# Hybrid transformer block: bidirectional mLSTM, windowed attention, modulated norms, gated feed-forward

A Trainium2 kernel in Tile, and a series of changes to it. Each change is traced through the code, then its result is given.

The kernel first accumulates two sections of the modulation vector on TensorE while the weight rows stream in, and turns them into the columns `scol` and `hcol`. Row tiles of 128 tokens, the first two already during that accumulation, pass through `prep_a` (load, mean square, root, scaling), `prep_t` (transpose into PSUM), `prep_m` and `prep_b` (modulation and a split into high and low F32R parts), and `slab` multiplies those parts with split weights. Gates, a recurrence in two directions, banded attention, an output projection and a gated feed-forward follow. Scratch tiles share the tags `r0` to `r15` of pool `R`, and PSUM tiles share tags such as `mm`, `tp` and `gx` with fixed slot counts. Tracked reads and writes order the engines, and `tc.keep_in_program_order` and `tc.issue_after` pin chosen instructions further.

## The inputs

The reference program's inputs, by name, type and shape:

~~~text
x: float32 [1, 1024, 1024]
c: float32 [1, 1024]
ctx: float32 [1, 256, 1024]
c_ctx: float32 [1024]
w_ada: float32 [1, 1024, 6144]
b_ada: float32 [1, 6144]
g_pre_mix: float32 [1, 1024]
w_in: float32 [1, 1024, 2320]
w_conv_qk: float32 [1, 3, 512]
b_gates: float32 [1, 16]
attn_sink: float32 [1, 8]
g_mlstm_out: float32 [1, 512]
w_out: float32 [1, 1024, 1024]
g_post_mix: float32 [1, 1024]
g_pre_ffn: float32 [1, 1024]
w_ffn_in: float32 [1, 1024, 5632]
w_ffn_out: float32 [1, 2816, 1024]
g_post_ffn: float32 [1, 1024]
~~~

## The kernel

This version passes the check below. Parts that the changes do not touch are left out, as marked.

~~~python
from contextlib import ExitStack
import numpy as np
import concourse.bacc as bacc
import concourse.bass as bass
import concourse.tile as tile
from concourse import mybir
from concourse.bass_utils import run_bass_kernel_spmd
F32 = mybir.dt.float32
F32R = mybir.dt.float32r
AF = mybir.ActivationFunctionType
ALU = mybir.AluOpType
PSUM = bass.MemoryType.PSUM
ADD, SUB, MUL, MAX, MIN = ALU.add, ALU.subtract, ALU.mult, ALU.max, ALU.min
P = 128
D = 1024
KT = D // P
S = 1024
NT = S // P
L = 256
NC_ = L // P
H = 2816
HT = H // P
EPS = 1e-6
NEG = -1.0e30
PW = 642
TILES = ["mk0", "mk1", "ak", "mq0", "mq1", "aq0", "aq1", "aq2", "aq3", "mo0", "mo1", "mo2", "mo3"]
CID, CUP, CLO, CSEL, CIND = 0, 128, 256, 384, 512
NCONST = 576
VSIL, VCONV, VGML, VBADA, VGPM, VGPF = 0, 16, 28, 32, 64, 72
NVEC = 80
PLAN_ML = "T0 A0 A1 A2 A3 T1 T2 T3 M0 M1 T4 V0 N0 M2 M3 M4 O z V1 w s N1 x"
PLAN = "T0 A0 A1 A2 A3 T1 T2 T3 N0 M0 T4 M1 M2 N1 M3 M4 O z l"
PLAN13 = "T0 A0 A1 A2 A3 m T1 T2 P0 T3 N0 M0 T4 M1 P1 M2 N1 M3 P2 M4 O P3 l"
WLOADS = {8: (0, 1), 9: (2,), 10: (3,), 11: (4,), 12: (5, 6), 13: (7,)}
def body(tc, x, ctx, vecs, bcv, bada, gqm, gqf, wada, ws1, ws2, wt, wout, wfi, wfo,
         const, cosc, sinc, out):
    nc = tc.nc
    pe, act, dve, pool = nc.tensor, nc.scalar, nc.vector, nc.gpsimd
    dma = nc.sync.dma_start
    def open_pool(name, bufs=1, side="left", space=None):
        kw = dict(name=name, bufs=bufs, reuse_waits="tile")
        if space is not None:
            kw["space"] = space
        else:
            kw["side"] = side
        p = tc.tile_pool(**kw)
        return p, p.__enter__()
    def close(p):
        p[0].__exit__(None, None, None)
    def split(hi, lo, raw):
        act.copy(hi, raw)
        dve.tensor_tensor(lo, raw, hi.bitcast(F32), SUB)
    def load_split(hi, lo, src, raw):
        r = dma(raw, src)
        split(hi, lo, raw)
        return r
    def mm3(ps, a, b, first, last, more=False):
        kw = dict(skip_group_check=more)
        pe.matmul(ps, a[0], b[0], start=first, stop=False, **kw)
        pe.matmul(ps, a[0], b[1], start=False, stop=False, **kw)
        pe.matmul(ps, a[1], b[0], start=False, stop=last, **kw)
    def bcast(ap_row, n=P):
        return ap_row.broadcast_to([n, ap_row.shape[-1]])
    def hcast(t, n=4, w=P):
        return t.rearrange("p (h o) -> p h o", o=1).broadcast_to([t.shape[0], n, w])
    cp = open_pool("const")
    c = cp[1]
    cst = c.tile([P, NCONST], F32, name="cst")
    vec = c.tile([P, NVEC], F32, name="vec")
    bcr = c.tile([P, 24], F32, name="bcr")
    epst = c.tile([P, 1], F32, name="epst")
    one = c.tile([P, 1], F32, name="one")
    ones = c.tile([P, P], F32, name="ones")
    mF = c.tile([P, P], F32, name="mF")
    mB = c.tile([P, P], F32, name="mB")
    csil = c.tile([P, KT, 2], F32, name="csil")
    st = c.tile([P, 64], F32, name="st")
    scol = c.tile([P, 2, KT], F32, name="scol")
    hcol = c.tile([P, 2, KT], F32, name="hcol")
    sfc = c.tile([P, KT], F32, name="sfc")
    hfc = c.tile([P, KT], F32, name="hfc")
    c.tile([P, 32], F32, name="pad")
    dma(vec, vecs)
    pool.memset(epst, EPS)
    pool.memset(one, 1.0)
    pool.memset(ones, 1.0)
    ident = cst[:, CID:CID + P]
    up, lw = cst[:, CUP:CUP + P], cst[:, CLO:CLO + P]
    sel, ind = cst[:, CSEL:CSEL + P], cst[:, CIND:CIND + 64]
    act.activation(csil, vec[:, VSIL:VSIL + 16].rearrange("p (k t) -> p k t", t=2), AF.Silu)
    tc.keep_in_program_order(act.activation(st[:, 63:64], epst, AF.Sqrt))
    convw = vec[:, VCONV:VCONV + 12].rearrange("p (i t) -> p i t", t=3)
    def bcol(i):
        return vec[:, VBADA + 8 * i:VBADA + 8 * i + 8]
    gtm_d = tc.dram_tile([1, D], F32, name="gtm_d")
    rp = open_pool("R")
    def R(k, name, shape, dt=F32):
        t = rp[1].tile([P, 1152 if k < 4 else 1024], dt, name=name, tag=f"r{k}")
        n = int(np.prod(shape))
        v = t[:, 0:n]
        if len(shape) == 2:
            v = v.rearrange("p (a b) -> p a b", b=shape[1])
        elif len(shape) == 3:
            v = v.rearrange("p (a b c) -> p a b c", b=shape[1], c=shape[2])
        elif len(shape) == 4:
            v = v.rearrange("p (a b c d) -> p a b c d", b=shape[1], c=shape[2], d=shape[3])
        return v
    vp = open_pool("V")
    V = vp[1].tile([P, NT, 4, 129], F32, name="V")
    Vc = vp[1].tile([P, NC_, 4, 129], F32, name="Vc")
    vp[1].tile([P, 88], F32, name="padv")
    av2 = vp[1].tile([P, NT + NC_, 4, 64], F32R, name="av2")
    G = vp[1].tile([P, 4, 16, 4], F32, name="G")
    pool.memset(V[:, :, :, 128:129], 1.0)
    pool.memset(G, 0.0)
    psA = open_pool("psA", space=PSUM)
    pa = psA[1]
    htp = open_pool("hT", side="right")
    hh = [htp[1].tile([P, 4, S], F32R, name=f"hh{i}") for i in range(2)]
    hl = [htp[1].tile([P, 4, S], F32R, name=f"hl{i}") for i in range(2)]
    ch, cl = [], []
    gp = open_pool("gcol")
    ucol = gp[1].tile([P, P], F32, name="ucol")
    emcol = gp[1].tile([P, P], F32, name="emcol")
    wkcol = gp[1].tile([P, P], F32, name="wkcol")
    decb = gp[1].tile([P, 128], F32, name="decb")[:, 0:64]
# ... lines 127 to 130 left out
    w1h = [q1.tile([P, 4, 384], F32R, name=f"w1h{i}")[:, :, 0:272] for i in range(2)]
    w1l = [q1.tile([P, 4, 384], F32R, name=f"w1l{i}")[:, :, 0:272] for i in range(2)]
    q1.tile([P, 64], F32, name="padw")
    cs4 = q1.tile([P, KT, 4], F32R, name="cs4")
    cz4 = q1.tile([P, KT, 4], F32, name="cz4")
    split(cs4[:, :, 0:2], cs4[:, :, 2:4], csil)
    pool.memset(cz4, 0.0)
    dve.tensor_copy(cz4[:, :, 0:2], csil)
    def w2_tile(part, i, name):
        return q1.tile([P, 4 * 384], F32R, name=name, tag=f"w2{part}{i}")
    xts, hraw, xd = {}, {}, {}
    def rms_r(dst, ss):
        act.activation(dst, ss, AF.Sqrt, bias=epst, scale=1.0 / D)
        dve.reciprocal(dst, dst)
    def prep_a2(i):
        tc.keep_in_program_order(act.activation(xts[i], xts[i], AF.Copy, scale=st[:, 10 + i:11 + i]))
    def prep_a(i, parts=(0, 1)):
        j = i - NT
        xt = xts[i] = R(4 + i % 4, f"xt{i}", (D,))
        xd[i] = dma(xt, x[i * P:(i + 1) * P] if i < NT else ctx[j * P:(j + 1) * P])
        hraw[i] = R((2, 3)[i] if i < 2 else (12, 13, 8, 9, 10, 11)[i % 6], f"hraw{i}", (KT, P))
        sq = act.activation(hraw[i].rearrange("p a b -> p (a b)"), xt, AF.Square, accum_out=st[:, i:i + 1])
        if i > 1:
            tc.keep_in_program_order(sq)
        if 1 not in parts:
            tc.keep_in_program_order(act.activation(st[:, 10 + i:11 + i], st[:, i:i + 1], AF.Sqrt, bias=epst, scale=1.0 / D))
            return
        rms_r(st[:, 10 + i:11 + i], st[:, i:i + 1])
        pool.tensor_scalar(xt, xt, st[:, 10 + i:11 + i], 1.0, MUL, MUL)
    pts = {}
    def prep_t(i, keep=False):
        xt = xts.pop(i)
        pts[i] = []
        for b in range(2):
            pt = pa.tile([P, 4, P], F32, name="pt", tag="tp" if i else "mm", bufs=2 if i else 4)
            for k in range(4):
                kk = 4 * b + k
                t = pe.transpose(pt[:, k, :], xt[:, kk * P:(kk + 1) * P], ident)
                if keep and not kk:
                    tc.keep_in_program_order(t)
            pts[i].append(pt)
    raw2 = {}
    def prep_m(i):
        if i not in pts:
            prep_t(i)
        rw = hraw.pop(i)
        raw2[i] = [rw[:, 4 * b:4 * b + 4] for b in range(2)]
        for b in range(2):
            r = dve.tensor_tensor(raw2[i][b], pts[i][b], hcast(scol[:, i // NT, 4 * b:4 * b + 4]), MUL)
            if i == 1:
                tc.keep_in_program_order(r)
    def prep_b(i):
        if i not in raw2:
            prep_m(i)
        q, j = (0, i) if i < NT else (1, i - NT)
        hs, ls = (hh, hl) if i < NT else (ch, cl)
        tok = slice(j * P, (j + 1) * P)
        raws_ = raw2.pop(i)
        for b in (1, 0) if i == 0 else range(2):
            r = (dve if i < 2 else pool).tensor_tensor(raws_[b], raws_[b], hcast(hcol[:, q, 4 * b:4 * b + 4]), ADD)
            if i < 2:
                tc.keep_in_program_order(r)
            if i == 0 and b:
                w1_split(1, (1,))
        if i == 0:
            r2 = st[:, 12:13]
            tc.keep_in_program_order(dve.reciprocal(r2, r2))
        for b in range(2):
            h_ = hs[b][:, :, tok]
            if i + b == 0:
                for k in range(4):
                    act.activation(h_[:, k], pts[i][b][:, k], AF.Identity, scale=scol[:, q, k:k + 1],
                                   bias=hcol[:, q, k:k + 1])
            else:
                tc.keep_in_program_order(act.copy(h_, raws_[b]))
            r = dve.tensor_tensor(ls[b][:, :, tok], raws_[b], h_.bitcast(F32), SUB)
            if i == 0:
                tc.keep_in_program_order(r)
        if i == 0:
            prep_a2(2)
    def slab_load(hi, lo, src, n, k0):
        for k in (0, 2):
            load_split(hi[:, k:k + 2], lo[:, k:k + 2], src[:, k:k + 2], R((14, 15)[k // 2], f"wr{n}_{k0}{k}", (2, n)))
    w1r = {}
    def w1_load(i):
        w1r[i] = R(i, f"wr1_{i}", (4, 272))
        return dma(w1r[i], ws1[:, i]).ins
    def w1_split(i, part=None):
        if part is None or 0 in part:
            for k in (0, 2):
                r = act.copy(w1h[i][:, k:k + 2], w1r[i][:, k:k + 2])
                if part:
                    tc.keep_in_program_order(r)
        for k in (0, 1) if part is None else part:
            sl = slice(2 * k, 2 * k + 2)
            r = dve.tensor_tensor(w1l[i][:, sl], w1r[i][:, sl], w1h[i][:, sl].bitcast(F32), SUB)
            if part:
                tc.keep_in_program_order(r)
    PLAIN = {1: (0, 2, 4), 0: (0, 3, 7)}
    last, nsp, late = None, 0, []
    for sec in (1, 0):
        pr = [pa.tile([4, 512], F32, name=f"pr{sec}{i}", tag="mm", bufs=4) for i in range(2)]
        for kt in range(KT):
            w = R(8 + kt, f"wa{sec}_{kt}", (D,))
            with tc.issue_after(last) if last is not None else ExitStack():
                last = dma(w, wada[kt * P:(kt + 1) * P, sec * D:(sec + 1) * D]).ins
            if kt in PLAIN[sec]:
                ops = ((cz4, w),)
            else:
# ... lines 240 to 243 left out
            ops = [(kt, *o) for o in ops]
            if (sec, kt) == (0, KT - 2):
                late = ops[1:]
                ops = ops[:1]
            if (sec, kt) == (0, KT - 1):
                ops += late
            for n, (k, a, b) in enumerate(ops):
                for i in range(2):
                    r = pe.matmul(pr[i], a[:, k, :], b[:, i * 512:(i + 1) * 512], start=kt == 0 and n == 0,
                                  stop=kt == KT - 1 and n == len(ops) - 1)
                    if late:
                        tc.keep_in_program_order(r)
            if (sec, kt) == (1, 0):
                with tc.issue_after(last):
                    dma(cst, const)
                    last = dma(bcr, bcast(bcv)).ins
                dve.tensor_scalar(mF, up, -1.0, -NEG, ADD, MUL)
                dve.tensor_scalar(mB, lw, -1.0, -NEG, ADD, MUL)
            if (sec, kt) == (0, 1):
                for i in range(2):
                    with tc.issue_after(last):
                        prep_a(i)
                        last = xd[i].ins
                prep_t(0)
            if (sec, kt) in ((0, 3), (0, 7)):
                with tc.issue_after(last):
                    last = w1_load(kt // 7)
                if kt == 3:
                    w1_split(0)
            if (sec, kt) == (0, 6):
                prep_t(1, True)
                prep_m(0)
                prep_m(1)
        r4 = Vc.rearrange("p n h v -> p (n h v)")[0:4, 0:D]
        act.copy(r4[:, 0:512], pr[0])
        dve.tensor_copy(r4[:, 512:D], pr[1])
        if sec == 0:
            w1_split(1, (0,))
            with tc.issue_after(last):
                prep_a(2, (0,))
        pc_ = pa.tile([P, KT, 4], F32, name="pcol", tag="gx", bufs=2)
        for kt in range(KT):
            pe.transpose(pc_[:, kt, :], r4[:, kt * P:(kt + 1) * P], ident[0:4, 0:4])
        for q in range(2):
            t = (hcol, scol)[sec][:, q]
            if sec:
                dve.scalar_tensor_tensor(t, pc_[:, :, q], 1.0, bcol(1), ADD, ADD)
                dve.tensor_tensor(t, pc_[:, :, 2 + q], t, ADD)
                dve.tensor_tensor(t, t, vec[:, VGPM:VGPM + 8], MUL)
            else:
                for b in (bcol(0), t):
                    tc.keep_in_program_order(dve.tensor_tensor(t, pc_[:, :, q if b is not t else 2 + q], b, ADD))
    pool.memset(Vc[:, :, :, 128:129], 1.0)
    ch += [R(i, f"ch{i}", (4, L), F32R) for i in range(2)]
    cl += [R(2 + i, f"cl{i}", (4, L), F32R) for i in range(2)]
    def hop(i, kt):
        b, k = kt // 4, kt % 4
        if i < NT:
            sl = slice(i * P, (i + 1) * P)
            return hh[b][:, k, sl], hl[b][:, k, sl]
        sl = slice((i - NT) * P, (i - NT + 1) * P)
        return ch[b][:, k, sl], cl[b][:, k, sl]
    def slab(i, n, wh, wl):
        ps = pa.tile([P, 512], F32, name="slab", tag="mm", bufs=4)
        if i == 0 and n == 272:
            for kt in range(KT):
                b, k = kt // 4, kt % 4
                for w in (wh, wl):
                    pe.matmul(ps[:, :n], hop(i, kt)[0], w[b][:, k], start=kt == 0 and w is wh, stop=False)
            for kt in range(KT):
                b, k = kt // 4, kt % 4
# ... lines 315 to 320 left out
    def vrow(i):
        return V[:, i] if i < NT else Vc[:, i - NT]
    def s1(i):
        ps = slab(i, 272, w1h, w1l)
        sf = i + 2 if i < NT else i - NT
        sb = 9 - i if i < NT else 1 - (i - NT)
        dve.tensor_tensor(G[:, 0:2, sf, :], ps[:, 0:8].rearrange("p (k h) -> p k h", h=4),
                          bcr[:, 0:8].rearrange("p (k h) -> p k h", h=4), ADD)
        dve.tensor_tensor(G[:, 2:4, sb, :], ps[:, 8:16].rearrange("p (k h) -> p k h", h=4),
                          bcr[:, 8:16].rearrange("p (k h) -> p k h", h=4), ADD)
        split(av2[:, i, 0::3], av2[:, i, 1:3], ps[:, 16:144].rearrange("p (g v) -> p g v", v=64))
        act.copy(vrow(i)[:, 0, 0:128], ps[:, 144:272])
    NI = NT + NC_
    NFILL = 3
    w2h, w2l, s2ps = [], [], {}
    def s2(i, bs=(0, 1)):
        if 0 in bs:
            s2ps[i] = pa.tile([P, 512], F32, name="slab", tag="mm", bufs=4)
        for b in bs:
            for k in range(4):
                mm3(s2ps[i][:, :384], hop(i, 4 * b + k), (w2h[b][:, k], w2l[b][:, k]), 4 * b + k == 0, 4 * b + k == 7)
        if 1 in bs:
            act.copy(vrow(i)[:, 1:4, 0:128], s2ps.pop(i)[:, 0:384].rearrange("p (h v) -> p h v", v=128))
    prep_b(0)
    prep_b(1)
    with tc.issue_after(xd[2].ins):
        prep_a(3)
    for i in range(NI):
        if i + 4 < NI:
            prep_a(i + 4)
        if i == 0:
            s1(i)
            prep_t(2, True)
        if i + 2 < NI:
            prep_b(i + 2)
        if i:
            s1(i)
        if i in (1, 2):
            b = i - 1
            w2h.append(w2_tile("h", b, f"w2h_{b}").rearrange("p (k n) -> p k n", k=4))
            w2l.append(w2_tile("l", b, f"w2l_{b}").rearrange("p (k n) -> p k n", k=4))
            with tc.issue_after(xd[i + 4].ins):
                for k in (0, 2):
                    raw = R(14 + k // 2, f"wr384_{k}", (2, 384))
                    dma(raw, ws2[:, b, k:k + 2])
                    tc.keep_in_program_order(act.copy(w2h[b][:, k:k + 2], raw))
                    dve.tensor_tensor(w2l[b][:, k:k + 2], raw, w2h[b][:, k:k + 2].bitcast(F32), SUB)
        if 3 <= i < 3 + 2 * NFILL:
            s2((i - 3) // 2, ((i - 3) % 2,))
    def gates():
# ... lines 371 to 379 left out
        act.activation(tm, tm, AF.Exp)
        act.activation(tm, tm, AF.Ln, bias=one)
        for d in range(2):
            f = G[:, 2 * d + 1].rearrange("p s h -> p (s h)")
            dve.scalar_tensor_tensor(lf[:, d * 64:d * 64 + 64], f, 0.0, tm[:, d * 64:d * 64 + 64], MIN, SUB)
        pg = pa.tile([P, 2, P], F32, name="pg", tag="gx", bufs=2)
        for d in range(2):
            r = slice(d * 64, d * 64 + 64)
            pe.matmul(pg[r, 0, :], lf[:, r], lw if d else up, start=True, stop=True)
            pe.matmul(pg[r, 1, :], G[:, 2 * d].rearrange("p s h -> p (s h)"), ident, start=True, stop=True)
        dve.tensor_copy(b, pg[:, 0, :])
        dve.tensor_tensor(u, pg[:, 1, :], b, SUB)
        dve.tensor_tensor_scan(cm[0:64], u[0:64], u[0:64], NEG, MAX, MAX)
        for i in range(2):
            pool.memset(v[i][64:128, 128:192], NEG)
        src = v[0]
        dve.tensor_copy(src[64:128, 0:128], u[64:128])
# ... lines 397 to 404 left out
        pr = pa.tile([1, 2, P], F32, name="pr", tag="gx", bufs=2)
        for i in range(2):
            pe.matmul(pr[0:1, i], bl[:, i:i + 1], ident, start=True, stop=True)
        pool.memset(mr, 0.0)
        dve.tensor_copy(rr.rearrange("p i d s h -> p i (d s h)"), pr)
        for d in range(2):
            for h in range(4):
                dve.tensor_tensor_scan(mr[:, d, 1:11, h], rr[:, 1, d, 0:10, h], rr[:, 0, d, 0:10, h], 0.0, MAX, ADD)
        pm = pa.tile([P, 1], F32, name="pm", tag="gx", bufs=2)
        pe.matmul(pm, mr.rearrange("p d s h -> p (d s h)"), one[0:1, 0:1], start=True, stop=True)
        mc, c1, dc = m[:, 0:1], m[:, 1:2], m[:, 2:3]
        dve.tensor_copy(mc, pm)
        dve.scalar_tensor_tensor(c1, mc, bl[:, 1:2], bl[:, 0:1], MAX, ADD)
        dve.tensor_tensor(c1, bl[:, 0:1], c1, SUB)
        act.activation(dc, c1, AF.Exp, bias=mc)
        win, amb, uc, di = lf, v[1][:, 0:P], tm, v[0][:, 0:64]
        dve.tensor_scalar(aa, cm, mc, -1.0, MAX, MUL)
        dve.tensor_tensor(amb, aa, b, SUB)
        act.activation(win, aa, AF.Exp, bias=mc)
        dve.tensor_scalar(uc, u, c1, None, ADD)
        dma(a_d, aa)
        dma(w_d, win)
        pt = pa.tile([P, 3, P], F32, name="pgt", tag="gx", bufs=2)
# ... lines 428 to 431 left out
        act.activation(wkcol, pt[:, 2], AF.Exp)
        dve.tensor_scalar(di, ind, dc, None, MUL)
        pd = pa.tile([P, 64], F32, name="pd", tag="gx", bufs=2)
        pe.matmul(pd, sel, di, start=True, stop=True)
        dve.tensor_copy(decb, pd)
    def rows_of(n, d):
        s_ = n + 2 if d == 0 else 9 - n
        return s_, d * 64 + s_ * 4
    w_dr = [tc.dram_tile([P, 2 * 4 * P], F32, name=f"w_dr{n}") for n in range(NT)]
    q_dr = tc.dram_tile([2, 2, P, S], F32, name="q_dr")
    def ml_weights(n):
        wt_ = R((6, 7, 8, 15, 12)[n % 5], f"w{n}", (2, 4, P))
        for d in range(2):
# ... lines 445 to 447 left out
            for h in range(4):
                dve.scalar_tensor_tensor(w[:, h], w[:, h], ucol[:, r0 + h:r0 + h + 1], mB if d else mF, ADD, ADD)
            act.activation(w, w, AF.Exp)
        dma(w_dr[n], wt_.rearrange("p d h t -> p (d h t)"))
# ... lines 452 to 460 left out
    k2 = [akp[1].tile([P, S + L], F32R, name=f"k2_{g}") for g in range(2)]
    c1t = [akp[1].tile([P, 2, 129], F32, name=f"c1t{d}") for d in range(2)]
    akp[1].tile([P, 112], F32, name="pada")
# ... lines 464 to 469 left out
    cost = q2.tile([P, S], F32, name="cost")
    sint = q2.tile([P, S], F32, name="sint")
# ... lines 472 to 475 left out
    def T(i, name):
        return q2.tile([P, S], F32, name=name, tag=f"s{i}")
    twd, tws = {}, {}
    def tload(j):
        wh = R(9 + j % 2, f"th{j}", (KT, P), F32R)
        wl = R(11 + j % 2, f"tl{j}", (KT, P), F32R)
        with tc.issue_after(xd[NI - 1].ins):
            twd[j] = load_split(wh, wl, wt[j], R(13 + j % 2, f"tw{j}", (KT, P)))
        tws[j] = wh, wl
    def tproj(j, with_ctx):
        wh, wl = tws.pop(j)
        ps = [pa.tile([P, 512], F32, name=f"t{j}_{i}", tag="mm", bufs=4) for i in range(2)]
        if with_ctx:
            ps.append(pa.tile([P, 4, P], F32, name=f"tc{j}", tag="tp", bufs=2).rearrange("p a b -> p (a b)"))
# ... lines 490 to 502 left out
    def conv(ps, w, dsts, scale):
        for seg, d in enumerate(dsts):
            n = L if seg else S
            rw = q2.tile([P, S + 2], F32, name="cr", tag="cr")
            pool.memset(rw[:, 0:1], 0.0)
            pool.memset(rw[:, n + 1:n + 2], 0.0)
            if seg:
                act.copy(rw[:, 1:1 + L], ps[2][:, :L])
# ... lines 511 to 513 left out
            t = R(15, "ct", (S,))[:, :n]
            dve.tensor_scalar(t, rw[:, 0:n], w[:, 0:1], None, MUL)
            dve.scalar_tensor_tensor(t, rw[:, 1:n + 1], w[:, 1:2], t, MUL, ADD)
            dve.scalar_tensor_tensor(t, rw[:, 2:n + 2], w[:, 2:3], t, MUL, ADD)
            act.activation(d, t, AF.Silu)
            if scale != 1.0:
                pool.tensor_scalar(d, d, scale, 1.0, MUL, MUL)
    shuf = [(i + 16) % 32 for i in range(32)]
    def rope(ps, dst, scale):
        a = q2.tile([P, S + 2], F32, name="ra", tag="cr")
        b = R(15, "rb", (S,))
        for i in range(2):
            sl = slice(i * 512, (i + 1) * 512)
            act.activation(a[:, sl], ps[i], AF.Copy, scale=scale)
            dve.scalar_tensor_tensor(dst[:, sl], ps[i], scale, cost[:, sl], MUL, MUL)
        dve.stream_shuffle(b, a[:, 0:S], shuf)
        pool.tensor_tensor(b, b, sint, MUL)
        dve.tensor_tensor(dst, dst, b, ADD)
    acc = {}
    def ada_rest(sec, j):
        a = acc[sec] = T(2, f"acc{sec}")
        pool.memset(a, 0.0)
        with tc.issue_after(twd[j].ins):
            if sec == 2:
                dma(a[0:1, :], bada[:, sec * D:(sec + 1) * D])
            for kt in range(KT):
                t = T((1, 3)[kt % 2], f"wb{sec}_{kt}")
                dma(t, wada[kt * P:(kt + 1) * P, sec * D:(sec + 1) * D])
                dve.scalar_tensor_tensor(a, t, csil[:, kt, 0:1], a, MUL, ADD)
    def ada_rest2(sec):
        a = acc[sec]
        if sec == 2:
            gr = T(1, "gr")[0:1]
            dma(gr, gqm)
            for i in range(2):
                sl = slice(i * 512, (i + 1) * 512)
                ps = pa.tile([1, 512], F32, name=f"ar{sec}{i}", tag="gx", bufs=2)
                pe.matmul(ps, ones[:, 0:1], a[:, sl], start=True, stop=True)
                dve.tensor_tensor(gr[:, sl], ps, gr[:, sl], MUL)
            dma(gtm_d, gr)
            return
        ps = pa.tile([P, KT], F32, name=f"ar{sec}", tag="gx", bufs=2)
        for kt in range(KT):
            pe.matmul(ps[:, kt:kt + 1], a[:, kt * P:(kt + 1) * P], one, start=True, stop=True)
        if sec == 3:
            dve.tensor_tensor(hfc, ps, bcol(2), ADD)
        else:
            dve.scalar_tensor_tensor(sfc, ps, 1.0, bcol(3), ADD, ADD)
            dve.tensor_tensor(sfc, sfc, vec[:, VGPF:VGPF + 8], MUL)
    cst_ = {}
    def mk_cols(j, d, s_):
        if s_ < 2:
            e = s_ if d == 0 else 1 - s_
            return mkc[:, j, e * P:(e + 1) * P]
        n = s_ - 2 if d == 0 else 9 - s_
        return mk[j][:, n * P:(n + 1) * P]
    def v_of(d, s_):
        if s_ < 2:
            return Vc[:, s_ if d == 0 else 1 - s_]
        return V[:, s_ - 2 if d == 0 else 9 - s_]
    def state(d, s_):
        return c1t[d] if s_ == 1 else cst_[(s_ - 2) // 2][:, (s_ - 2) % 2, d]
    def state_step(d, s_):
        r0 = d * 64 + s_ * 4
        vr = v_of(d, s_)
        pk = pa.tile([P, 4, 64], F32, name="pk", tag="tp", bufs=2)
# ... lines 580 to 583 left out
        pu = pa.tile([P, 2, 129], F32, name="pu", tag="gx", bufs=2)
        for h in range(4):
            j, hb = h // 2, h % 2
            pe.matmul(pu[hb * 64:hb * 64 + 64, j, :], kp[:, h, :], vr[:, h, :], start=True, stop=True)
        new = state(d, s_ + 1)
        if s_ == 0:
            dve.tensor_copy(new, pu)
        else:
            old = state(d, s_)
            for j in range(2):
                k_ = d * 32 + s_ * 2 + j
                dve.scalar_tensor_tensor(new[:, j], old[:, j], decb[:, k_:k_ + 1], pu[:, j], MUL, ADD)
    items = [(n, g) for n in range(NT) for g in range(2)]
    NIT = len(items)
    qhl, prs, wo = {}, {}, {}
    def q_load(i):
        n, g = items[i]
        qhl[i] = [qq.tile([P, 4, P], F32R, name=f"q{p}", tag=f"q{p}", bufs=3) for p in "hl"]
        for t, src in zip(qhl[i], aq_d):
            for d in range(2):
                dma(t[64 * d:64 * d + 64].bitcast(F32), src[4 * g:4 * g + 4, :, n * P:(n + 1) * P].rearrange("h d t -> d h t"))
    def ml_queries(d, j):
        t = qpp[1].tile([P, NT, P], F32, name=f"qb{d}{j}", tag="qb", bufs=2)
# ... lines 607 to 610 left out
        for m in range(NT):
            n = 7 - m if d else m
            pool.tensor_tensor(t[:, m], t[:, m], mq[j][:, n * P:(n + 1) * P], MUL)
        dma(q_dr[d, j], t.rearrange("p m t -> p (m t)"))
    rest = {"ak": 4, "mq1": 3, "aq1": 2}
    rest2 = {"mq1": 4, "aq1": 3, "aq3": 2}
    tload(0)
    for j, name in enumerate(TILES):
# ... lines 619 to 628 left out
        elif name == "ak":
            kr, ks = R(6, "kr", (S,)), R(7, "ks", (S,))
            rope(ps, kr, 1.0)
            kc = q2.tile([P, S + 2], F32, name="kc", tag="cr")
            act.copy(kc[:, 0:L], ps[2][:, :L])
            th = T(0, "kth")
            for a, b, w, dst in ((kr, ks, S, slice(0, S)), (kc[:, 0:L], kc[:, L:2 * L], L, slice(S, S + L))):
# ... lines 636 to 638 left out
                for g in range(2):
                    act.copy(k2[g][0:64, dst], (b if g else a)[0:64])
                    lo = (a if g else b)[64:P]
                    act.copy(t.bitcast(F32R), lo)
                    dve.tensor_tensor(k2[g][64:P, dst], lo, t, SUB)
        elif name.startswith("aq"):
            t = T(0, f"aq{i}")
# ... lines 646 to 651 left out
        else:
            t = R(14 if i == 3 else 15, "so", (S,))
            for k in range(2):
                act.activation(t[:, k * 512:(k + 1) * 512], ps[k], AF.Sigmoid)
            dve.tensor_scalar(t, t, vec[:, VGML + i:VGML + 1 + i], None, MUL)
            dma(so_d[i], t)
        if name in rest:
            ada_rest(rest[name], j + 1)
        if name == "aq3":
# ... lines 661 to 665 left out
            mask = qq.tile([P, 9, P], F32, name="mask")
# ... lines 667 to 688 left out
    mixt = mixp[1].tile([P, NT, 8, P], F32, name="mix")
# ... lines 690 to 692 left out
    for x_ in "hl":
        qa.tile([P, 4, P], F32R, name=f"t{x_}_", tag=f"pt{x_}", bufs=3)
    qa.tile([P, 80], F32, name="padq")
    for x_, n in (("pt", 3), ("po", 1)):
        pb.tile([P, 4, P], F32, name=x_, tag=x_, bufs=n)
    def bank():
        return pb.tile([P, 4, P], F32, name="pt", tag="pt", bufs=3)
    def two_banks():
        return [t.rearrange("p a b -> p (a b)") for t in (bank(), pb.tile([P, 4, P], F32, name="po", tag="po", bufs=1))]
# ... lines 702 to 712 left out
    def ml_scores(n):
        cols = slice(n * P, (n + 1) * P)
        wt_ = wts[n]
        pS = pb.tile([P, 1024], F32, name="s", tag="s", bufs=2)
# ... lines 717 to 725 left out
    def ml_values(n, d):
# ... lines 727 to 739 left out
        dn = qa.tile([P, 2, 2], F32, name="dn", tag="dn", bufs=4)
# ... lines 741 to 752 left out
    def ml_norm(n):
        hs = hss[n][0]
        sq = qa.tile([P, 4], F32, name="sq", tag="sq", bufs=2)
        for h in range(4):
            junk = qa.tile([P, P], mybir.dt.bfloat16, name="junk", tag="junk")
# ... lines 758 to 761 left out
    def ml_out(n):
        hs, so = hss.pop(n)
        pt = bank()
        for h in range(4):
            pe.transpose(pt[:, h, :], hs[:, h, :], ident)
        dve.tensor_tensor(mix[n][:, 4:8, :], pt, so, MUL)
    def wout_load(j):
        h, l = R(2 * j, f"woh{j}", (D,), F32R), R(2 * j + 1, f"wol{j}", (D,), F32R)
        raw = R(2 * j + 2, f"wor{j}", (D,)) if j < 7 else V.rearrange("p n h v -> p (n h v)")[:, 0:D]
        dma(raw, wout[j])
        act.copy(h, raw)
        pool.tensor_tensor(l, raw, h.bitcast(F32), SUB)
        wo[j] = h, l
    def blocks(n):
        kb0, kb1 = max(n - 1, 0), min(n + 1, NT - 1)
        return kb0, kb1, kb1 - kb0 + 1
    class Soft:
        def __init__(self, i):
            self.i = i
            self.n, self.g = items[i]
            self.pr = prs[i] = qa.tile([P, 4, PW], F32, name="pr_", tag="pr", bufs=3)
            sm = qa.tile([P, 2, 4], F32, name="sm", tag="sm", bufs=3)
            self.mn, self.l = sm[:, 0], sm[:, 1]
            pool.tensor_copy(self.pr[:, :, 0:1], nsk[:, 4 * self.g:4 * self.g + 4].rearrange("p (h o) -> p h o", o=1))
        def scores(self, h):
# ... lines 787 to 792 left out
            ps = pb.tile([P, 1024], F32, name="s", tag="s", bufs=2)
# ... lines 794 to 810 left out
    class Values:
        def __init__(self, i):
# ... lines 813 to 816 left out
            self.po = pb.tile([P, 4, P], F32, name="po", tag="po", bufs=1)
            self.p = {}
        def tr(self, t):
# ... lines 820 to 822 left out
            th = qa.tile([P, 4, P], F32R, name="th_", tag="pth", bufs=3)
            tl = qa.tile([P, 4, P], F32R, name="tl_", tag="ptl", bufs=3)
            split(th, tl, pt)
            self.p[t] = th, tl
        def mm(self, t):
            vt = self.kb0 + t if t < self.nb else NT + t - self.nb
            v2 = av2[:, vt, 2 * self.g:2 * self.g + 2].rearrange("p a v -> p (a v)")
            th, tl = self.p.pop(t)
            pe.matmul(self.po, v2, th, start=t == 0, stop=False)
            pe.matmul(self.po, v2, tl, start=False, stop=t == self.nt - 1)
        def out(self):
            g = self.g
            rg, ot = slice(g * 64, g * 64 + 64), slice(64 - g * 64, P - g * 64)
            o2 = qa.tile([P, 4, P], F32, name="o2", tag="o2", bufs=1)
            act.copy(o2[rg], self.po[ot])
            dve.tensor_tensor(mix[self.n][rg, 0:4, :], self.po[rg], o2[rg], ADD)
# ... lines 839 to 850 left out
    def msplit(n, hf):
        h, l = (qq.tile([P, 4, P], F32R, name=f"m{x_}{hf}", tag=f"q{x_}", bufs=3) for x_ in "hl")
        split(h, l, mix[n][:, 4 * hf:4 * hf + 4, :])
        mhl[n, hf] = h, l
# ... lines 855 to 862 left out
    for i in range(NIT):
# ... lines 864 to 869 left out
        for k in (PLAN_ML if i < NT else PLAN13 if i == NIT - 3 else PLAN).split():
# ... lines 871 to 894 left out
            elif op == "m":
                msplit(0, 0)
                ops_[0] = pb.tile([P, 1024], F32, name="op", tag="s", bufs=2)
# ... lines 898 to 901 left out
    def mm_t(b, *ts):
        for t in ts:
            b.mm(t)
# ... lines 905 to 932 left out
    bh = {x: [h2p[1].tile([P, 4, 512], F32R, name=f"b{x}{p}", tag=f"b{x}{p}") for p in "hl"] for x in ("11", "21", "22")}
# ... lines 934 to 938 left out
    NJ = HT // 2
# ... lines 940 to 943 left out
    def sub(out, a, b):
        dve.tensor_tensor(out, a, b, SUB)
    def add(out, a, b):
        dve.tensor_tensor(out, a, b, ADD)
    wops, raws, xts2, hx = {}, {}, {}, {}
    def wload(p):
        raws[p] = prp[1].tile([P, 2, KT, P], F32, name=f"wr{p}", tag="wr", bufs=2)
        for h in range(2):
            dma(raws[p][:, h], wfi[hid[p], h])
    def wgate(p, raw):
        w = prp[1].tile([P, 2, KT, P], F32R, name=f"wg{p}", tag="wg", bufs=3)
        split(w[:, 0], w[:, 1], raw)
        wops[p] = {"11": w[:, :, 0:4], "12": w[:, :, 4:8]}
    def wq4(p):
        r = raws[p]
        return r[:, 0, 0:4], r[:, 0, 4:8], r[:, 1, 0:4], r[:, 1, 4:8]
# ... lines 960 to 969 left out
    def xload(n):
        t = xts2[n] = qc.tile([P, D], F32, name="xt2", tag="xt2", bufs=3)
        dma(t, x[n * P:(n + 1) * P])
    def mixsplit(n, hf):
        h = prp[1].tile([P, 4, P], F32R, name="mh", tag="mh", bufs=2)
        l = prp[1].tile([P, 4, P], F32R, name="ml", tag="mlo", bufs=2)
        split(h, l, mix[n][:, 4 * hf:4 * hf + 4, :])
        mhl[n, hf] = h, l
    def ocol(n):
        return [st[:, 20 + 4 * n + i:21 + 4 * n + i] for i in range(4)]
    def opost1(n):
        ss, r1, _, _ = ocol(n)
        t = hx[n] = qc.tile([P, D], F32, name="t2", tag="tmp", bufs=2)
        act.activation(t, ops_[n], AF.Square, accum_out=ss)
        rms_r(r1, ss)
        dve.scalar_tensor_tensor(t, ops_[n], r1, GTm, MUL, MUL)
        add(xts2[n], xts2[n], t)
    def opost2(n):
        _, _, s2, r2 = ocol(n)
        act.activation(hx[n], xts2[n], AF.Square, accum_out=s2)
        rms_r(r2, s2)
        act.activation(hx[n], xts2[n], AF.Copy, scale=r2)
    def xstore(n):
        dma(x1_d[n * P:(n + 1) * P], xts2[n])
    def otr(n):
        for b in range(2):
            pt = hx[n, b] = bank()
            for k in range(4):
                kk = 4 * b + k
                pe.transpose(pt[:, k, :], hx[n][:, kk * P:(kk + 1) * P], ident)
    def omod(n, both=False):
        for kk in range(KT):
            s_, b_ = sfc[:, kk:kk + 1], hfc[:, kk:kk + 1]
            if both and kk > 3:
                dve.tensor_scalar(mix[n][:, kk], hx[n, 1][:, kk - 4], s_, b_, MUL, ADD)
            else:
                act.activation(mix[n][:, kk], hx[n, kk // 4][:, kk % 4], AF.Identity, scale=s_, bias=b_)
    def bsplit(n, b):
        half, i = n // 4, n % 4
        o = bh[f"{b + 1}{half + 1}"]
        tok = slice(i * P, (i + 1) * P)
        split(o[0][:, :, tok], o[1][:, :, tok], mix[n][:, 4 * b:4 * b + 4])
# ... lines 1012 to 1019 left out
    def tsums_last(step):
        q11, q12, q22 = mix[3][:, 0:4], mix[7][:, 0:4], mix[7][:, 4:8]
        if step == 0:
            hx["T1"] = t = prp[1].tile([P, 4, P], F32, name="t1x", tag="mlo", bufs=2)
# ... lines 1024 to 1027 left out
    def tsum4(i):
        q2, q21 = mix[i][:, 0:4], mix[i][:, 4:8]
        sub(q21, q21, q2)
    def h2parts(n, step):
        if n < 4:
            bsplit(n, step)
        elif step == 0:
            bsplit(n, 1)
        else:
            tsums(n - 4)
    def mm_fi(ps, w, b, first):
        for k in range(4):
            mm3(ps, (w[:, 0, k], w[:, 1, k]), b[k], first and k == 0, k == 3, more=not first)
    def bop(x):
        return [(bh[x][0][:, k], bh[x][1][:, k]) for k in range(4)]
    xv, zb, tm_ = {}, {}, {}
    def fi1(p):
        if p == 2:
            xv[p] = two_banks()
        else:
            t = pb.tile([P, D], F32, name=f"xv{p}", tag="s", bufs=2)
            xv[p] = [t[:, 0:512], t[:, 512:D]]
        mm_fi(xv[p][0], wops[p]["11"], bop("11"), True)
    def fi2(p):
        mm_fi(xv[p][1], wops[p]["12"], bop("21"), True)
    th = {}
    TSRC = {"T2": (8, 0, 0), "T1": (12, 4, 0), "T3": (0, 4, 4), "T4": (4, 0, 4)}
# ... lines 1055 to 1067 left out
    def tsp(x, i0, i1, parts="hl"):
        for kp in range(2):
            tsplit(x, kp, i0, i1, parts)
    def top(x):
        return [(th[x, k // 2][0][:, k % 2], th[x, k // 2][1][:, k % 2]) for k in range(4)]
    mixsplit(1, 1)
    xload(0)
    GTm = qc.tile([P, D], F32, name="GTm")
# ... lines 1076 to 1079 left out
    for n in range(1, NT):
        ops_[n] = pb.tile([P, D], F32, name="op", tag="s", bufs=2)
# ... lines 1082 to 1093 left out
        if n == 5:
            g2 = qc.tile([P, KT, P], F32, name="g2", tag="xt2", bufs=3)
# ... lines 1096 to 1124 left out
    es0 = prp[1].tile([P, 512], F32, name="es0", tag="mh", bufs=2)
# ... lines 1126 to 1138 left out
    def wop(p, x, parts="hl"):
        if x not in wops[p]:
            wops[p][x] = qw.tile([P, 2, 4, P], F32R, name=f"w{x}_{p}", tag=f"w{x}", bufs=2 if x == "22" else 1)
# ... lines 1142 to 1146 left out
    def tmp(p, x):
        tm_[p, x] = prp[1].tile([P, 512], F32, name=f"e{x}{p}", tag="mh" if x == "s" else "mlo", bufs=2)
        return tm_[p, x]
    def fm(p, k):
# ... lines 1151 to 1155 left out
        X = xv[p][0]
# ... lines 1157 to 1167 left out
    def es_add(p):
        s = tm_[p, "s"]
        add(s, s, xv[p][1])
    def es_silu(p):
        s = tm_[p, "s"]
        act.activation(s, s, AF.Silu)
    def v_copy(p):
        act.copy(tmp(p, "v"), xv[p][0])
    def v_add(p):
        v = tm_[p, "v"]
        add(v, v, zb[p])
    def fpost(p, k):
        X, V_ = xv[p]
# ... lines 1181 to 1190 left out
        elif k == 4:
            tm_[p, "a"] = gtp[1].tile([P, S], F32, name=f"a{p}", tag="a", bufs=3)
# ... lines 1193 to 1197 left out
    def fpost3(p):
        dve.tensor_tensor(tm_[p, "a"][:, 512:S], tm_[p, "u"], tm_[p, "v"], MUL)
    def astore(p):
        if p % 2:
            dma(a_d[hid[p]], tm_[p, "a"])
        else:
            dma(a_d[hid[p], :, 0:512], tm_[p, "a"][:, 0:512])
    def aq4(j):
        a1, a2 = tm_[2 * j, "a"], tm_[2 * j + 1, "a"]
        return a1[:, 0:512], a1[:, 512:S], a2[:, 0:512], a2[:, 512:S]
    def ssums_a(j):
        a11, a21, a12, a22 = aq4(j)
        sub(a11, a11, a21)
        add(a21, a21, a22)
    def ssums_b(j):
        a11, a21, a12, a22 = aq4(j)
        sub(a22, a22, a11)
        sub(a12, a12, a22)
    def sstore(j):
        for i in range(2):
            dma(s_d[hid[2 * j + i]], tm_[2 * j + i, "a"])
    bt = {}
    def bload(j):
        t = bt[j] = gtp[1].tile([P, 4, 512], F32, name=f"bt{j}", tag="bt")
        dma(t[:, 2], wfo[j, :, 0:512])
        dma(t[:, 1], wfo[j, :, 512:D])
        dma(t[:, 3], wfo[j + NJ, :, 0:512])
        dma(t[:, 0], wfo[j + NJ, :, 512:D])
# ... lines 1226 to 1235 left out
    def gload(k):
        if k == 0:
            gt["acc"] = gtp[1].tile([P, D], F32, name="gacc")
            pool.memset(gt["acc"], 0.0)
            dma(gt["acc"][0:1], bada[:, 5 * D:6 * D])
        t = gt[k] = gtp[1].tile([P, D], F32, name=f"wf{k}", tag="wf")
# ... lines 1242 to 1252 left out
    def gmul():
        for i in range(2):
            sl = slice(i * 512, (i + 1) * 512)
            dve.tensor_tensor(gt["acc"][:, sl], gt["p", i], gt[KT][:, sl], MUL)
    def wsums(p, xs="S3 S1 S2 S4"):
        for x in xs.split():
            wsum(p, x)
# ... lines 1260 to 1295 left out
    g3 = gtp[1].tile([P, 4, 512], F32, name="g3", tag="bt").rearrange("p a b -> p (a b)")[:, 0:KT * P]
# ... lines 1297 to 1379 left out
    NQ = 7 * NJ
# ... lines 1381 to 1389 left out
    def fload(r):
# ... lines 1391 to 1393 left out
        t = pool_[1].tile([P, 2, 2, 512], F32, name=f"fr{r}", tag=tag, bufs=n)
# ... lines 1395 to 1399 left out
    def fop(q):
# ... lines 1401 to 1403 left out
        o = pool_[1].tile([P, 2, D], F32R, name=f"fo{q}", tag=tag, bufs=n)
        split(o[:, 0], o[:, 1], fraw.pop(q))
        fopd[q] = o
        if q % 2:
            fload(q // 2 + 4)
    def fmm(bk, q, m, last):
        s_, j = q // NJ + 1, q % NJ
        fresh = s_ in (1, 2, 3)
        o = fopd[q]
        t = slice(m * P, (m + 1) * P)
        mm3(bk[m], (o[:, 0, t], o[:, 1, t]), (o[:, 0, 512:D], o[:, 1, 512:D]), fresh and j == 0, last, more=not fresh)
    X4, Y4 = [], []
    ROWS = (0, 2, 1, 3)
    def fstep(q):
        y = q // NJ + 1 in (2, 3, 6)
        for m in ROWS:
            fmm(Y4 if y else X4, q, m, False)
    LAST = HT - 1
    for p in range(4, HT):
# ... lines 1423 to 1463 left out
        else:
            X4 += two_banks()
            t = pb.tile([P, D], F32, name="fx2", tag="s", bufs=2)
# ... lines 1467 to 1503 left out
    def fcol(n):
        return [st[:, 20 + 4 * n + i:21 + 4 * n + i] for i in range(3)]
    def half_done(n, c_, src, dst):
        if dst is not src:
            dve.tensor_tensor(dst, src, GTf[:, c_ * 512:(c_ + 1) * 512], MUL)
        act.activation(prp[1].tile([P, 512], F32, name="jk", tag="mh", bufs=2), src, AF.Square, accum_out=fcol(n)[c_])
        if dst is src:
            dve.tensor_tensor(dst, src, GTf[:, c_ * 512:(c_ + 1) * 512], MUL)
    def x1load(n):
        xres[n] = R(n, f"xr{n}", (2, 512))
        dma(xres[n].rearrange("p a b -> p (a b)"), x1_d[n * P:(n + 1) * P])
    def row_done(n, parts):
        s0, s1_, r = fcol(n)
        dve.tensor_tensor(r, s0, s1_, ADD)
        rms_r(r, r)
        row_out(n, parts)
    def row_out(n, parts):
        r = fcol(n)[2]
        for c_, t in enumerate(parts):
            dve.scalar_tensor_tensor(t, t, r, xres[n][:, c_], MUL, ADD)
            dma(out[n * P:(n + 1) * P, c_ * 512:(c_ + 1) * 512], t)
    def spost(s_, m):
# ... lines 1526 to 1542 left out
        elif s_ == 7:
            s0, b_, r = fcol(4 + m)
            act.activation(prp[1].tile([P, 512], F32, name="jk", tag="mh", bufs=2), X4[m], AF.Square, accum_out=s0)
# ... lines 1546 to 1549 left out
    LA = 4
    for s_ in range(1, 8):
        q0 = (s_ - 1) * NJ
        KL = 4 if s_ == 7 else 2
        if s_ == 2:
            t = pb.tile([P, D], F32, name="fy0", tag="s", bufs=2)
# ... lines 1556 to 1623 left out
    def slab(z):
        return cc(z.reshape(2, 4, P, -1).transpose(2, 0, 1, 3))
# ... lines 1626 to 1633 left out
    def ttile(z):
        return z.reshape(KT, P, P).transpose(1, 0, 2)
# ... lines 1636 to 1657 left out
def kernel(**inputs):
    ins = pack(inputs)
    nc = bacc.Bacc("TRN2", target_bir_lowering=False, num_devices=1, dynamic_dma_scratch_size=1024)
    args = {k: nc.dram_tensor(f"in_{k}", v.shape, mybir.dt.from_np(v.dtype), kind="ExternalInput").ap() for k, v in ins.items()}
    args["out"] = nc.dram_tensor("out_0", (S, D), F32, kind="ExternalOutput").ap()
# ... lines 1663 to 1667 left out
~~~

## The check

Each version is built for the chip and then run in the instruction-level simulator with its race detector on. The run must end, and the outputs must be finite and agree with the reference within bounds. A version can fail by a data race (a PSUM bank conflict among them), a semaphore race, a deadlock, NaN or inf, wrong values, a read of memory that it has not written, or a refusal by the build. The simulator fills memory that was never written with NaN and refuses most reads of bytes that still belong to an earlier tile. Tile gives a tile its slot at its first write; tiles of one tag take their slots in the order in which the code first writes them, while other ready work may be reordered; a deadlock over slots is found when the kernel is built.

## Change 1, to the kernel above

~~~diff
--- before.py
+++ after.py
@@ -344,7 +344,7 @@
     prep_b(0)
     prep_b(1)
     with tc.issue_after(xd[2].ins):
-        prep_a(3)
+        prep_a(3, (0,))
     for i in range(NI):
         if i + 4 < NI:
             prep_a(i + 4)
@@ -353,6 +353,10 @@
             prep_t(2, True)
         if i + 2 < NI:
             prep_b(i + 2)
+        if i == 0:
+            r = st[:, 13:14]
+            dve.reciprocal(r, r)
+            tc.keep_in_program_order(pool.tensor_scalar(xts[3], xts[3], r, 1.0, MUL, MUL))
         if i:
             s1(i)
         if i in (1, 2):
~~~

The change calls `prep_a(3, (0,))`, which stops after the square root, and puts the reciprocal of `st[:, 13:14]` and a kept GpSimd scaling of `xts[3]` after `prep_b(2)`. Two things are to be checked: whether `xts[3]` is scaled exactly once by the inverted root before `prep_t(3)` transposes it, and whether the kept order forms no cycle with the slot waits of `prep_a(4)` and `prep_b(2)`.

`prep_a(3, (0,))` squares `xts[3]` into `st[:, 3:4]`, writes the root to `st[:, 13:14]` and returns before `rms_r` and the GpSimd scaling. The other special reciprocal, on `r2 = st[:, 12:13]`, touches a different column, and `prep_a2` is called with 2 only. So `dve.reciprocal(r, r)` at `i == 0` inverts column 13 once, and `pool.tensor_scalar` scales `xts[3]` once. `prep_t(3)` is reached through `prep_b(3)` at `i == 1`, later in the code, and the tracked write to `xts[3]` makes it wait.

`prep_a(4)` takes `r4`, last held by `xt0`, which `prep_t(0)` has read, and `r10`, last held by `wa0_2` of section 0. `prep_b(2)` works on `hraw[2]` and `pts[2]`, whose `tp` slots were freed by `prep_m(1)`. None of these reads the scaled `xts[3]`. Its tag `r7` is next taken by `xt7`, in `prep_a(7)` at `i == 3`. The kept scaling waits only on work that stands before it, and its first reader stands after it, so no circle closes.

Verdict: it passes the check.

Result: the version passed the check.

## Change 2, on top of change 1

~~~diff
--- before.py
+++ after.py
@@ -216,12 +216,12 @@
         w1r[i] = R(i, f"wr1_{i}", (4, 272))
         return dma(w1r[i], ws1[:, i]).ins
     def w1_split(i, part=None):
-        if part is None or 0 in part:
+        if part is None or -1 in part:
             for k in (0, 2):
                 r = act.copy(w1h[i][:, k:k + 2], w1r[i][:, k:k + 2])
                 if part:
                     tc.keep_in_program_order(r)
-        for k in (0, 1) if part is None else part:
+        for k in (0, 1) if part is None else part if part[0] >= 0 else ():
             sl = slice(2 * k, 2 * k + 2)
             r = dve.tensor_tensor(w1l[i][:, sl], w1r[i][:, sl], w1h[i][:, sl].bitcast(F32), SUB)
             if part:
@@ -275,6 +275,8 @@
                 prep_m(0)
                 prep_m(1)
         r4 = Vc.rearrange("p n h v -> p (n h v)")[0:4, 0:D]
+        if sec == 0:
+            w1_split(1, (-1,))
         act.copy(r4[:, 0:512], pr[0])
         dve.tensor_copy(r4[:, 512:D], pr[1])
         if sec == 0:
~~~

The change puts the ScalarE copies of `w1_split` under part -1 and adds a `w1_split(1, (-1,))` call ahead of the two `r4` copies. Two things are to be checked: whether the calls with parts -1, 0 and 1 together write all of `w1h[1]` and `w1l[1]` before `slab` reads them, and whether the kept copies from `w1r[1]` can finish without waiting on anything behind the `r4` copies.

`w1_split(1, (-1,))` meets `-1 in part` and makes both ScalarE copies, into `w1h[1][:, 0:2]` and `w1h[1][:, 2:4]`; since `part[0] >= 0` is false its second loop is empty. `w1_split(1, (0,))`, still present after the `r4` copies, makes no copy and writes `w1l[1][:, 0:2]`. `w1_split(1, (1,))` in `prep_b(0)` writes `w1l[1][:, 2:4]`. `w1_split(0)` has `part` None and does all four steps. `s1(0)` follows `prep_b(0)` in the code, and each subtraction reads a `w1h[1]` slice copied earlier. All four slices are written before `slab` reads them.

The kept copies read `w1r[1]`, loaded by `w1_load(1)` at `kt` = 7 of section 0, behind the load of `wa0_7`. That weight tile takes `r15`, freed by section 1's use of `wa1_7`. `w1r[1]` takes `r1`, and its next tile there, `ch1`, is first written in `prep_b(8)`. The destination `w1h[1]` has its own tile. Section 0's `r4` copies read `pr[0]` and `pr[1]`; neither the load nor the copies read `r4`, so the copies finish without it.

Verdict: it passes the check.

Result: the version passed the check.

## Change 3, on top of change 1

~~~diff
--- before.py
+++ after.py
@@ -203,11 +203,7 @@
                                    bias=hcol[:, q, k:k + 1])
             else:
                 tc.keep_in_program_order(act.copy(h_, raws_[b]))
-            r = dve.tensor_tensor(ls[b][:, :, tok], raws_[b], h_.bitcast(F32), SUB)
-            if i == 0:
-                tc.keep_in_program_order(r)
-        if i == 0:
-            prep_a2(2)
+            dve.tensor_tensor(ls[b][:, :, tok], raws_[b], h_.bitcast(F32), SUB)
     def slab_load(hi, lo, src, n, k0):
         for k in (0, 2):
             load_split(hi[:, k:k + 2], lo[:, k:k + 2], src[:, k:k + 2], R((14, 15)[k // 2], f"wr{n}_{k0}{k}", (2, n)))
~~~

The change removes the `prep_a2(2)` call from the end of `prep_b(0)` and lets the scheduler order that function's subtractions into `ls` freely. Two things are to be checked: whether the `ls` slices for row tile 0 are still written after `h_` and before `slab` reads them, and whether `xts[2]` holds rows scaled by `st[:, 12:13]` when `prep_t(2, True)` transposes it.

For row tile 0, `hh` slices are written by `AF.Identity` activations at b = 0 and by a kept `act.copy(h_, raws_[b])` at b = 1. `dve.tensor_tensor(ls[b][:, :, tok], raws_[b], h_.bitcast(F32), SUB)` reads `h_`, and `slab(0, ...)` reads `hl` through `hop`. Both links are tracked read-after-write dependencies, which hold without the keep. The first place stands.

`xts[2]` is filled by the load in `prep_a(2, (0,))`. As 1 is not in `parts`, that call returns after the root in `st[:, 12:13]`, before `pool.tensor_scalar(xt, xt, ...)`. In the version it starts from, the only scaling of this tile was `prep_a2(2)`, and its one call is now gone. `prep_b(0)` still inverts `st[:, 12:13]`, but no instruction multiplies `xts[2]` by it.

`prep_t(2, True)` thus transposes the raw input. `prep_m(2)` multiplies by `scol` and `prep_b(2)` adds `hcol`; neither divides by the row's root. Rows 256 to 383 enter the slabs unnormalised, each off by its own root, and the projections built on them are wrong.

Verdict: it gives wrong values.

Result: the version gave wrong values.

~~~text
output 0 (1, 1024, 1024): relative error 3.411e-02 (under 2e-2 is asked for); farthest at (0, 354, 530): -1.5754892826080322 for -3.1529552936553955
~~~
